# Two-layer transformer with adaptive norm, attention, Fourier mixing and gated feed-forward

A Trainium2 kernel in raw Bass, and a series of changes to it. Each change is traced through the code, then its result is given.

The sync engine streams 184 weight tiles through the two slots of `w_raw`, and the gpsimd engine splits each into `w_hi` and `w_lo`. The tensor engine multiplies activations, split the same way, by these halves in three matmuls per product, into PSUM banks that the scalar and vector engines empty. The scalar engine also loads rows of the adaptive-norm weights into the two slots of `ada_w`, where the vector engine reduces them to modulation vectors. The tensor, scalar and vector engines each run their own loop over `DEPTH` layers. Semaphores order the engines, and `Count` objects track most of the values that the waits of these three need, with `over` and `over_layers` rebasing them per trip.

## The inputs

The reference program's inputs, by name, type and shape:

~~~text
x_prompt: float32 [1, 128, 1024]
x_sample: float32 [1, 512, 1024]
cache_k: float32 [1, 2, 8, 128, 64]
cache_v: float32 [1, 2, 8, 128, 64]
c: float32 [1, 1024]
c_ctx: float32 [1024]
w_ada: float32 [2, 1024, 9216]
b_ada: float32 [2, 9216]
ln_g: float32 [2, 3, 1024]
ln_b: float32 [2, 3, 1024]
w_ff1_up: float32 [2, 1024, 5632]
w_ff1_down: float32 [2, 2816, 1024]
w_in: float32 [2, 1024, 4096]
rpb: float32 [2, 8, 15, 31]
w_fourier: float32 [2, 512, 1024]
w_na_out: float32 [2, 512, 1024]
w_out: float32 [2, 1024, 1024]
w_ff2_up: float32 [2, 1024, 5632]
w_ff2_down: float32 [2, 2816, 1024]
~~~

## The kernel

This version passes the check below. Parts that the changes do not touch are left out, as marked.

~~~python
import numpy as np
from contextlib import ExitStack
import concourse.bass as bass
from concourse import mybir
F32 = mybir.dt.float32
F32R = mybir.dt.float32r
BF16 = mybir.dt.bfloat16
ALU = mybir.AluOpType
ACT = mybir.ActivationFunctionType
AX_X = mybir.AxisListType.X
P = 128
D = 1024
KD = D // P
DEPTH = 2
LAT, CTX = 512, 128
T = LAT + CTX
HT = T // 2
FF = 2816
HEADS, HD = 8, 64
NA = HEADS * HD
GRID_W, ROWS = 64, LAT // 64
WIN = 16
ATTN_SCALE = HD ** -0.5
ALPHA = (2 * DEPTH) ** 0.25
LN_EPS = 1e-5
NEG = -1e30
GROUPS = (8, 8, 6)
QTILE = 16
QB = GRID_W // QTILE
WCOLS = 32
KEY0 = (0, 8, 24, 32)
VTILES = ((0, 1), (4, 5), (5, 6), (2, 3))
BIAS_KIND = (0, 1, 1, 2)
BIAS_OFF = (16, 8, 0)
TW = 48
RW = 64
SEGS = (((0, HT, 0),), ((HT, LAT, 0), (LAT, T, 1)))
ADA_SUB = 3 * KD
TILES = 92
USES = 264
FFN_USES, MIX_GATES = 44, 8
class Count:
    def __init__(self, sem, per_layer, first=0):
        self.sem, self.per_layer, self.first = sem, per_layer, first
        self.base, self.n = first, 0
    def at(self, back=0):
        return self.base + (self.n - back)
    def next(self, k=1):
        self.n += k
        return self.at()
def over(eng, trips, steps, body, met):
    met()
    kept = [(c, c.base, c.n) for c, _ in steps]
    with eng.Fori(0, trips) as i:
        for c, s in steps:
            c.base, c.n = eng.snap(c.at() + i * s), 0
        body(i)
        for c, s in steps:
            assert c.n == s, (c.sem, c.n, s)
    for (c, base, n), (_, s) in zip(kept, steps):
        c.base, c.n = base, n + trips * s
def over_layers(eng, counts, body):
    with eng.Fori(0, DEPTH) as layer:
        for c in counts:
            c.base, c.n = eng.snap(layer * c.per_layer + c.first), 0
        body(layer)
        for c in counts:
            assert c.n == c.per_layer, (c.sem, c.n, c.per_layer)
    for c in counts:
        c.base, c.n = c.first + DEPTH * c.per_layer, 0
def build(nc, a, debug=None):
    ctx = ExitStack()
    with ctx:
        def sb(name, shape, dt=F32):
            return ctx.enter_context(nc.sbuf_tensor(name, shape, dt))
        def sem(name):
            return ctx.enter_context(nc.semaphore(name))
        X = sb("X", [P, KD, T])
# ... lines 79 to 91 left out
        lnb = sb("lnb", [P, DEPTH * 3 * KD])
        bada = sb("bada", [P, (1 + DEPTH * 3) * ADA_SUB])
        mods = [sb(f"mods{s}", [P, 2, ADA_SUB]) for s in range(3)]
        acc4 = sb("acc4", [P, 2, 2])
        epsc = sb("epsc", [P, 1])
# ... lines 97 to 99 left out
        def at(name, off, shape, dt=F32):
            size = 4 * int(np.prod(shape[1:]))
            assert off + size <= zone_bytes, (name, off + size)
            return nc.alloc_sbuf_tensor_at(name, shape, dt, offset=z0 + off)
# ... lines 104 to 108 left out
        std = at("std", 46080, [P, 2, HT])
        u32 = at("u32", 48640, [P, 4, HT])
        craw = at("craw", 0, [P, 2, D])
        cst = at("cst", 8192, [P, 4, P])
# ... lines 113 to 117 left out
        V = at("V", 32768, [P, 9, 256])
        G = at("G", 41984, [P, 4, ROWS, TW])
# ... lines 120 to 122 left out
        PT = at("PT", 58880, [P, 3, 384])
# ... lines 124 to 141 left out
        psum = ctx.enter_context(nc.psum_tensor("psum", [P, 8, 512], F32))
        def bank(u, b, lo, hi, p0=0, p1=P):
            return psum[p0:p1, 2 * (u % 4) + b, lo:hi]
# ... lines 145 to 148 left out
        s_whi = sem("w_hi_done")
        s_wsplit = sem("w_split")
        s_wstart = sem("w_tile_started")
        s_aload = [sem(f"ada_loaded{s}") for s in range(2)]
        s_adone = sem("ada_chunk_done")
        s_csilu = sem("csilu_done")
        s_init = sem("constants_ready")
        s_full = sem("psum_full")
        s_free = sem("psum_free")
        s_func = sem("function_done")
        s_h = sem("hidden_ready")
        s_dve = sem("vector_step")
        s_mods = sem("mods_ready")
        s_u32 = sem("modulated")
        s_u = sem("u_ready")
        s_mean = sem("mean_ready")
        s_xc = sem("centred")
        s_sq = sem("squared")
        s_xn = sem("normed")
        s_y = sem("post_norm_done")
        s_att = sem("attention_inputs")
        s_max = sem("max_ready")
        s_cc = sem("cached_scores_copied")
        s_exp = sem("exp_done")
        s_o = sem("head_output_ready")
        s_p = sem("probs_ready")
        s_pt = sem("probs_transposed")
        s_ptc = sem("probs_copied")
        s_mix = sem("branch_inputs_split")
        s_mrg = sem("merged_split")
        s_kv = sem("kv_stored")
        s_out = sem("y_stored")
        def pool_met(s):
            nc.gpsimd.sem_inc(s_stands["pool"], 1)
        def pe_met():
            nc.tensor.sem_inc(s_stands["pe"], 1)
        def act_met():
            nc.scalar.sem_inc(s_stands["act"], 1)
        def dve_met():
            nc.vector.sem_inc(s_stands["dve"], 1)
        s_stands = {e: sem("wait_taken_" + e) for e in ("pool", "pe", "act", "dve")}
        block = ctx.enter_context(nc.Block())
        def make(which):
            per = dict(PER_LAYER)
            sems = dict(
                tile=s_wstart, use=s_free, full=s_full, func=s_func, h=s_h, mods=s_mods, u32=s_u32,
                u=s_u, mean=s_mean, xc=s_xc, sq=s_sq, xn=s_xn, y=s_y, att=s_att, max=s_max,
                cc=s_cc, exp=s_exp, p=s_p, pt=s_pt, ptc=s_ptc, o=s_o, mix=s_mix, mrg=s_mrg,
                kv=s_kv, ada=s_adone, dve=s_dve)
            first = dict(use=4, ada=ADA_SUB, mods=1, u=2 * KD, u32=2 * KD, dve=FIRST_DVE)
            return {k: Count(sems[k], per[k], first.get(k, 0)) for k in which}
        @block.sync
        def _(sp):
            for k in range(KD):
                sp.dma_start(X[:, k, :], a["xT"][k]).then_inc(s_x, 16)
            sp.dma_start(cst[:, :, :], a["dft_small"]).then_inc(s_cst, 16)
            sp.dma_start(ident[:, :], a["eye"]).then_inc(s_cst, 16)
            sp.dma_start(lng[:, :], a["lng"]).then_inc(s_cst, 16)
            sp.dma_start(lnb[:, :], a["lnb"]).then_inc(s_cst, 16)
            for s in range(2):
                sp.dma_start(w_raw[:, s, :, :], a["wstream"][s]).then_inc(s_wload[s], 16)
            for c in range(QTILE):
                for r in range(ROWS):
                    src = a["rpb"][:, ROWS - 1 - r:2 * ROWS - 1 - r, QTILE - 1 - c:QTILE - 1 - c + TW]
                    sp.dma_start(a["gath"][:, c * ROWS + r, :, :], src).then_inc(s_gath, 16)
            with sp.Fori(1, DEPTH * TILES // 2) as j:
                for s in range(2):
                    sp.wait_ge(s_wsplit, j * 2 + (s - 1))
                    sp.dma_start(w_raw[:, s, :, :], a["wstream"][j * 2 + s]).then_inc(s_wload[s], 16)
            sp.wait_ge(s_y, DEPTH * PER_LAYER["y"])
            for k in range(KD):
                sp.dma_start(a["yT"][k], X[:, k, :]).then_inc(s_out, 16)
            sp.wait_ge(s_out, 16 * KD)
        @block.gpsimd
        def _(pool):
            with pool.Fori(0, DEPTH * TILES // 2) as j:
                for s in range(2):
                    pool.wait_ge(s_wload[s], j * 16 + 16)
                    pool.wait_ge(s_wstart, j * 2 + s)
                    pool_met(s)
                    pool.tensor_scalar(w_hi[:, s, :, :], w_raw[:, s, :, :], 1.0, 0.0, ALU.mult,
                                       ALU.add).then_inc(s_whi, 1)
                    pool.wait_ge(s_whi, j * 2 + (s + 1))
                    pool.tensor_tensor(w_lo[:, s, :, :], w_raw[:, s, :, :],
                                       w_hi[:, s, :, :].bitcast(F32), ALU.subtract).then_inc(s_wsplit, 1)
        @block.tensor
        def _(pe):
            C = make("tile use full h u mean sq att p pt ptc o mix mrg".split())
            tile, use = C["tile"], C["use"]
            slot = [0]
            def products(out, left, right, first, last):
                (lh, ll), (rh, rl) = left, right
                pe.matmul(out, lh, rh, start=first, stop=False)
                pe.matmul(out, lh, rl, start=False, stop=False)
                return pe.matmul(out, ll, rh, start=False, stop=last)
            class Tiles:
                def __init__(self):
                    self.left = 0
                def block(self, n=1, as_moving=False):
                    if self.left == 0:
                        pe.wait_ge(s_wsplit, tile.at() + 1)
                        self.left, self.fresh = 16, True
                        self.s = slot[0]
                        slot[0] ^= 1
                    b = 16 - self.left
                    self.left -= n
                    view = [w[:, self.s, b:b + n, :] for w in (w_hi, w_lo)]
                    return view
                def started(self, mm):
                    if self.fresh:
                        mm.then_inc(s_wstart, 1)
                        tile.next()
                        self.fresh = False
            use_no = [0]
            def next_use():
                pe.wait_ge(s_free, use.at(3))
                use.next()
                use_no[0] += 1
                return use_no[0] - 1
            def all_evacuated():
                pe.wait_ge(s_free, use.at())
            def filled(mm):
                mm.then_inc(s_full, 1)
                C["full"].next()
            def stationary(tiles, outs, moving, nk):
                for k in range(nk):
                    wh, wl = tiles.block()
                    wh, wl = wh[:, 0, :], wl[:, 0, :]
                    for i, (out, mv) in enumerate(zip(outs, moving)):
                        rh, rl = mv(k)
                        m1 = pe.matmul(out, wh, rh, start=(k == 0), stop=False)
                        tiles.started(m1)
                        pe.matmul(out, wh, rl, start=False, stop=False)
                        mm = pe.matmul(out, wl, rh, start=False, stop=(k == nk - 1))
                return mm
            def half(th, tl, h):
                return lambda k: (th[:, k, h * HT:(h + 1) * HT], tl[:, k, h * HT:(h + 1) * HT])
            def norm():
                u = [next_use(), next_use()]
                pe.wait_ge(s_free, use.at(2))
                for h in range(2):
                    for k in range(KD):
                        mm = pe.matmul(bank(u[h], 0, 0, HT), ones[:, :], X[:, k, h * HT:(h + 1) * HT],
                                       start=(k == 0), stop=(k == KD - 1))
                    mm.then_inc(s_mean, 1)
                for h in range(2):
                    for k in range(KD):
                        pe.wait_ge(s_sq, C["sq"].next())
                        mm = pe.matmul(bank(u[h], 1, 0, HT), ones[:, :], sq[:, k, h * HT:(h + 1) * HT],
# ... lines 298 to 300 left out
            def down(nk, mh, ml, n0, n1, tiles):
                for n in range(n0, n1):
                    u = next_use()
                    mm = stationary(tiles, [bank(u, h, 0, HT) for h in range(2)],
                                    [half(mh, ml, h) for h in range(2)], nk)
                    filled(mm)
            def pairs(trips, tiles_per, uses_per, body, extra=()):
                assert tiles_per % 2 == 0 and uses_per % 4 == 0
                start = use_no[0]
                over(pe, trips, [(tile, tiles_per), (use, uses_per), (C["full"], uses_per)]
                     + list(extra), body, pe_met)
                use_no[0] = start + uses_per * trips
            def ffn():
                for size in GROUPS:
                    def up(i):
                        tiles = Tiles()
                        for m in range(2):
                            pair = tiles.block(16)
                            for h in range(2):
                                u = next_use()
                                for b in range(2):
                                    for k in range(KD):
                                        wh, wl = [w[:, b * KD + k, :] for w in pair]
                                        rh, rl = half(Uh, Ul, h)(k)
                                        out = bank(u, b, 0, HT)
                                        m1 = pe.matmul(out, wh, rh, start=(k == 0), stop=False)
                                        tiles.started(m1)
                                        pe.matmul(out, wh, rl, start=False, stop=False)
                                        mm = pe.matmul(out, wl, rh, start=False, stop=(k == KD - 1))
                                filled(mm)
                    pe.wait_ge(s_u, C["u"].at())
                    pairs(size // 2, 2, 4, up)
                    pe.wait_ge(s_h, C["h"].next(2 * size))
                    if size == 8:
                        pairs(2, 2, 4, lambda i: down(8, Hh, Hl, 0, 4, Tiles()))
                    else:
                        down(size, Hh, Hl, 0, KD, Tiles())
                norm()
                C["u"].next(2 * KD)
# ... lines 340 to 381 left out
            def token_major():
                wh, wl = [w.rearrange("p (k c) n -> p k (c n)", k=KD) for w in vf_tiles.block(16)]
                for t in range(T // P):
                    u = next_use()
                    for k in range(KD):
                        uh, ul = Uh[:, k, t * P:(t + 1) * P], Ul[:, k, t * P:(t + 1) * P]
                        out = bank(u, 0, 0, 256)
                        m1 = pe.matmul(out, uh, wh[:, k, :], start=(k == 0), stop=False)
                        vf_tiles.started(m1)
                        pe.matmul(out, uh, wl[:, k, :], start=False, stop=False)
                        mm = pe.matmul(out, ul, wh[:, k, :], start=False, stop=(k == KD - 1))
                    filled(mm)
# ... lines 394 to 429 left out
            def mixing():
                pe.wait_ge(s_u, C["u"].at())
                for hh in range(2):
                    att_half[0] = hh
                    tiles = Tiles()
                    for m in range(4):
                        u = next_use()
                        filled(stationary(tiles, [bank(u, h, 0, HT) for h in range(2)],
                                          [half(Uh, Ul, h) for h in range(2)], KD))
                    token_major()
                    all_evacuated()
                    pe.wait_ge(s_att, C["att"].next(64 if hh == 0 else 32))
                    attention()
                token_major()
                token_major()
                fourier()
                def gates(i):
                    tiles = Tiles()
                    for pair in range(2):
                        for m in range(2):
                            blk = tiles.block(16)
                            for h in range(2):
                                u = next_use()
                                for b in range(2):
                                    for k in range(KD):
                                        wh, wl = [w[:, b * KD + k, :] for w in blk]
                                        rh, rl = half(Uh, Ul, h)(k)
                                        out = bank(u, b, 0, HT)
                                        m1 = pe.matmul(out, wh, rh, start=(k == 0), stop=False)
                                        tiles.started(m1)
                                        pe.matmul(out, wh, rl, start=False, stop=False)
                                        mm = pe.matmul(out, wl, rh, start=False, stop=(k == KD - 1))
                                filled(mm)
                        blk = tiles.block(16)
                        for m in range(2):
                            for h in range(2):
                                u = next_use()
                                for b, src in enumerate(((Yh, Yl), (Oh, Ol))):
                                    for k in range(4):
                                        wh, wl = [w[:, m * 8 + b * 4 + k, :] for w in blk]
                                        rh, rl = half(*src, h)(k)
                                        out = bank(u, b, 0, HT)
                                        m1 = pe.matmul(out, wh, rh, start=(k == 0), stop=False)
                                        tiles.started(m1)
                                        pe.matmul(out, wh, rl, start=False, stop=False)
                                        mm = pe.matmul(out, wl, rh, start=False, stop=(k == 3))
                                filled(mm)
                pe.wait_ge(s_mix, C["mix"].next())
                pairs(2, 6, 16, gates)
                pe.wait_ge(s_mrg, C["mrg"].next())
                pairs(2, 2, 4, lambda i: down(KD, Mh, Ml, 0, 4, Tiles()))
                norm()
                C["u"].next(2 * KD)
            def layer(l):
                use_no[0] = 0
                ffn()
                mixing()
                ffn()
                assert slot[0] == 0 and use_no[0] == USES
            pe.wait_ge(s_init, 3)
            pe.wait_ge(s_cst, 64)
            over_layers(pe, list(C.values()), layer)
        @block.scalar
        def _(act):
            C = make("use full func mods u32 u xc sq xn y att max cc exp pt ptc o ada kv".split())
            use = C["use"]
            def load_ada(chunk, s):
                act.dma_start(ada_w[:, s, :], a["ada"][chunk]).then_inc(s_aload[s], 16)
            def ada_pair():
                for s in (1, 0):
                    c = act.snap(C["ada"].at())
                    act.wait_ge(s_adone, c)
                    load_ada(c + 1, s)
                    C["ada"].next()
            def modulate(h, m):
                for k in range(KD):
                    act.wait_ge(s_y, C["y"].next())
                    act.wait_ge(s_u, C["u"].at() + (h * KD + k - 3))
                    for lo, hi, v in SEGS[h]:
                        i = act.activation(u32[:, k % 4, lo - h * HT:hi - h * HT], X[:, k, lo:hi], ACT.Identity,
                                           bias=m[:, v, k:k + 1], scale=m[:, v, KD + k:KD + k + 1])
                    i.then_inc(s_u32, 1)
                    C["u32"].next()
            def norm(l, s, nxt):
                for h in range(2):
                    for k in range(KD):
                        act.wait_ge(s_xc, C["xc"].next())
                        act.activation(sq[:, k, h * HT:(h + 1) * HT], X[:, k, h * HT:(h + 1) * HT],
                                       ACT.Square).then_inc(s_sq, 1)
                        C["sq"].next()
                for h in range(2):
                    act.wait_ge(s_full, C["full"].next())
                    act.activation(std[:, h, :], bank(use_no[0] + h, 1, 0, HT), ACT.Sqrt,
                                   bias=epsc[:, 0:1]).then_inc(s_func, 1)
                    C["func"].next()
                use.next(2)
                use_no[0] += 2
                act.wait_ge(s_mods, C["mods"].next())
                for h in range(2):
                    for k in range(KD):
                        act.wait_ge(s_xn, C["xn"].next())
                        act_met()
                        col = act.snap(l * (3 * KD) + (s * KD + k))
                        act.activation(X[:, k, h * HT:(h + 1) * HT], X[:, k, h * HT:(h + 1) * HT], ACT.Identity,
                                       bias=lnb[:, bass.ds(col, 1)], scale=lng[:, bass.ds(col, 1)]).then_inc(s_y, 1)
                    modulate(h, nxt)
                C["u"].next(2 * KD)
            use_no = [0]
            def skip(n):
                use.next(n)
                C["full"].next(n)
                use_no[0] += n
            def ffn(l, s):
                for size in GROUPS:
                    def up(i):
                        for _ in range(4):
                            u = use_no[0]
                            act.wait_ge(s_full, C["full"].next())
                            act.wait_ge(s_free, use.at(1))
                            act.activation(sg[:, u % 2, :], bank(u, 1, 0, HT), ACT.Silu).then_inc(s_func, 1)
                            C["func"].next()
                            use.next()
                            use_no[0] += 1
                        ada_pair()
                    start = use_no[0]
                    over(act, size // 2, [(use, 4), (C["full"], 4), (C["func"], 4), (C["ada"], 2)], up, act_met)
                    use_no[0] = start + 2 * size
                    skip(KD)
                ada_pair()
                norm(l, s, mods[(s + 1) % 3])
            def attention(hh):
                units = [(h, j) for h in range(4) for j in range(QB)] + [(h, QB) for h in range(4)]
# ... lines 562 to 586 left out
            def mixing(l):
                for hh in range(2):
                    if hh == 0:
                        act.wait_ge(s_gath, 16 * P)
                    act.wait_ge(s_free, use.at(-1))
                    srcs = [(G[:, :, :, :], a["gath_lh"][l * 2 + hh]), (V[:, 8, :], a["cv"][l * 2 + hh])]
                    if hh == 0:
                        srcs += [(ckT[:, :, :], a["ck"][l]), (mask[:, :, :], a["mask"])]
                    for dst, src in srcs:
                        act.dma_start(dst, src).then_inc(s_att, 16)
                        C["att"].next(16)
                    skip(4)
                    for t in range(5):
                        act.wait_ge(s_full, C["full"].next())
                        if t < 3:
                            i = act.activation(V[0:64, 4 + t, :], bank(use_no[0], 0, 0, 256, 64, 128), ACT.Copy)
                        if 0 < t < 4:
                            i = act.activation(V[64:128, 3 + t, :], bank(use_no[0], 0, 0, 256, 0, 64), ACT.Copy)
                        if t < 4:
                            i.then_inc(s_func, 1)
                            C["func"].next()
                        use.next()
                        use_no[0] += 1
                    ada_pair()
                    ada_pair()
                    act.wait_ge(s_free, use.at())
                    act.dma_start(a["new_k"][l * 2 + hh], kT[:, :, LAT:T]).then_inc(s_kv, 16)
                    act.dma_start(a["new_v"][l * 2 + hh], V[:, 7, :]).then_inc(s_kv, 16)
                    C["kv"].next(32)
                    attention(hh)
                skip(10)
                skip(14)
                def gates(i):
                    for pair in range(2):
                        for m in range(2):
                            for h in range(2):
                                u = use_no[0]
                                act.wait_ge(s_full, C["full"].next())
                                act.wait_ge(s_free, use.at(3))
                                for b in range(2):
                                    q = act.activation(sig[:, m * 2 + h, b, :], bank(u, b, 0, HT), ACT.Sigmoid)
                                q.then_inc(s_func, 1)
                                C["func"].next()
                                use.next()
                                use_no[0] += 1
                        skip(4)
                        for _ in range(1 + pair):
                            ada_pair()
                start = use_no[0]
                over(act, 2, [(use, 16), (C["full"], 16), (C["func"], 8), (C["ada"], 6)], gates, act_met)
                use_no[0] = start + 32
                over(act, 2, [(C["ada"], 2)], lambda i: ada_pair(), act_met)
                skip(KD)
                norm(l, 1, mods[2])
            def layer(l):
                use_no[0] = 0
                ffn(l, 0)
                mixing(l)
                ffn(l, 2)
            act.dma_start(craw[:, 0, :], a["c"].partition_broadcast(P)).then_inc(s_csilu, 16)
            act.dma_start(craw[:, 1, :], a["c_ctx"].partition_broadcast(P)).then_inc(s_csilu, 16)
            act.dma_start(bada[:, :], a["bada"]).then_inc(s_csilu, 16)
            load_ada(0, 0)
            act.wait_ge(s_csilu, 48)
            act.activation(csilu[:, :, :], craw[:, :, :], ACT.Silu).then_inc(s_csilu, 16)
            with act.Fori(0, ADA_SUB // 2) as i:
                for s in (1, 0):
                    act.wait_ge(s_adone, i * 2 + (1 - s))
                    load_ada(i * 2 + (2 - s), s)
            act.wait_ge(s_mods, 1)
            act.wait_ge(s_x, 16 * KD)
            for h in range(2):
                for k in range(KD):
                    if h * KD + k >= 4:
                        act.wait_ge(s_u, h * KD + k - 3)
                    for lo, hi, v in SEGS[h]:
                        i = act.activation(u32[:, k % 4, lo - h * HT:hi - h * HT], X[:, k, lo:hi], ACT.Identity,
                                           bias=mods[0][:, v, k:k + 1], scale=mods[0][:, v, KD + k:KD + k + 1])
                    i.then_inc(s_u32, 1)
            over_layers(act, list(C.values()), layer)
            act.wait_ge(s_kv, DEPTH * PER_LAYER["kv"])
            act.wait_ge(s_aload[0], ((1 + DEPTH * 3) * ADA_SUB // 2 + 1) * 16)
        @block.vector
        def _(dve):
            C = make("use full func h mods u32 u mean xc xn att kv max cc exp p pt o mix mrg ada dve".split())
            use = C["use"]
            use_no = [0]
            def link(i):
                i.then_inc(s_dve, 1)
                dve.wait_ge(s_dve, C["dve"].next())
            def mark(i, name):
                i.then_inc(C[name].sem, 1)
                C[name].next()
            def free(i):
                i.then_inc(s_free, 1)
                use.next()
                use_no[0] += 1
            def ada_pair(target, where, loaded, at=None):
                for s in range(2):
                    dve.wait_ge(s_aload[s], loaded)
                    link(dve.tensor_tensor_reduce(junk[:, :], ada_w[:, s, :], csilu[:, 0, :], 1.0, 0.0, ALU.mult,
                                                  ALU.add, acc4[:, 0, s:s + 1]))
                    i = dve.tensor_tensor_reduce(junk[:, :], ada_w[:, s, :], csilu[:, 1, :], 1.0, 0.0,
                                                 ALU.mult, ALU.add, acc4[:, 1, s:s + 1])
                    i.then_inc(s_adone, 1)
                    C["ada"].next()
                    dve.wait_ge(s_adone, C["ada"].at())
                link(dve.tensor_copy(target[:, :, bass.ds(where, 2)], acc4[:, :, :]))
            def finish_mods(m, q, half_gate):
                for v in range(2):
                    link(dve.tensor_tensor(m[:, v, :], m[:, v, :], bada[:, bass.ds(q * ADA_SUB, ADA_SUB)], ALU.add))
                if half_gate:
                    link(dve.tensor_scalar(m[:, :, KD:2 * KD], m[:, :, KD:2 * KD], 1.0, None, ALU.add))
                    i = dve.tensor_scalar(m[:, :, 2 * KD:], m[:, :, 2 * KD:], 0.5, None, ALU.mult)
                else:
                    i = dve.tensor_scalar(m[:, :, KD:2 * KD], m[:, :, KD:2 * KD], 1.0, None, ALU.add)
                mark(i, "mods")
                dve.wait_ge(s_mods, C["mods"].at())
            def split_u():
                for h in range(2):
                    for k in range(KD):
                        dve.wait_ge(s_u32, C["u32"].next())
                        cols = slice(h * HT, (h + 1) * HT)
                        link(dve.tensor_copy(Uh[:, k, cols], u32[:, k % 4, :]))
                        mark(dve.tensor_tensor(Ul[:, k, cols], u32[:, k % 4, :], Uh[:, k, cols].bitcast(F32),
                                               ALU.subtract), "u")
            def scale_x():
                dve.wait_ge(s_u, C["u"].at())
                link(dve.tensor_scalar(X[:, :, :], X[:, :, :], ALPHA, None, ALU.mult))
# ... lines 716 to 732 left out
            def down(m, n_of, count):
                for n in range(count):
                    u = use_no[0]
                    dve.wait_ge(s_full, C["full"].next())
                    dve.wait_ge(s_free, use.at())
                    for h in range(2):
                        for lo, hi, v in SEGS[h]:
                            x = X[:, bass.ds(n_of(n), 1), lo:hi].rearrange("p a n -> p (a n)")
                            g = m[:, v, bass.ds(n_of(n) + 2 * KD, 1)]
                            i = dve.scalar_tensor_tensor(x, bank(u, h, lo - h * HT, hi - h * HT), g, x,
                                                         ALU.mult, ALU.add)
                    free(i)
            def down_loop(m):
                start = use_no[0]
                over(dve, 2, [(use, 4), (C["full"], 4)], lambda i: down(m, lambda n: i * 4 + n, 4),
                     dve_met)
                use_no[0] = start + KD
            def ffn(l, s):
                nxt = (s + 1) % 3
                scale_x()
                base = C["ada"].n
                chunk = 0
                for size in GROUPS:
                    def up(i):
                        for m in range(2):
                            for h in range(2):
                                u = use_no[0]
                                b = u % 2
                                dve.wait_ge(s_func, C["func"].next())
                                C["full"].next()
                                free(dve.tensor_tensor(hf[:, b, :], sg[:, b, :], bank(u, 0, 0, HT), ALU.mult))
                                dve.wait_ge(s_free, use.at())
                                at = bass.ds(i * 2 + m, 1)
                                hh, hl = [t[:, at, h * HT:(h + 1) * HT].rearrange("p a n -> p (a n)")
                                          for t in (Hh, Hl)]
                                link(dve.tensor_copy(hh, hf[:, b, :]))
                                mark(dve.tensor_tensor(hl, hf[:, b, :], hh.bitcast(F32), ALU.subtract), "h")
                        ada_pair(mods[nxt], i * 2 + chunk, loads(l, base + chunk, i))
                    start = use_no[0]
                    over(dve, size // 2, [(use, 4), (C["full"], 4), (C["func"], 4), (C["h"], 4), (C["ada"], 2),
                                          (C["dve"], 4 + 3)], up, dve_met)
                    use_no[0] = start + 2 * size
                    chunk += size
                    if size == 8:
                        down_loop(mods[s])
                    else:
                        down(mods[s], lambda n: n, KD)
                ada_pair(mods[nxt], chunk, loads(l, base + chunk, 0))
                norm(mods[nxt], l * 3 + (s + 1), nxt != 1)
            def loads(l, chunk, i):
                return (l * (3 * ADA_SUB) + (i * 2 + (ADA_SUB + chunk + 2))) * 8
            def attention(hh):
                units = [(h, j) for h in range(4) for j in range(QB)] + [(h, QB) for h in range(4)]
# ... lines 786 to 822 left out
            def split_from(src, hi, lo):
                link(dve.tensor_copy(hi, src))
                return dve.tensor_tensor(lo, src, hi.bitcast(F32), ALU.subtract)
            def mixing(l):
                scale_x()
                base = C["ada"].n
                chunk = 0
                for hh in range(2):
# ... lines 831 to 845 left out
                    for _ in range(2):
                        ada_pair(mods[2], chunk, loads(l, base + chunk, 0))
                        chunk += 2
                    dve.wait_ge(s_att, C["att"].next(64 if hh == 0 else 32))
# ... lines 850 to 882 left out
                def gates(i):
                    for pair in range(2):
                        for _ in range(4):
                            dve.wait_ge(s_func, C["func"].next())
                            C["full"].next()
                            dve.wait_ge(s_free, use.at())
                            dve.sem_inc(s_free, 1)
                            use.next()
                            use_no[0] += 1
# ... lines 892 to 902 left out
                        if pair == 0:
                            ada_pair(mods[2], i * 6 + chunk, loads(l, base + chunk, i * 3))
                        else:
                            for e in (2, 4):
                                ada_pair(mods[2], i * 6 + (chunk + e), loads(l, base + chunk + e, i * 3))
                start = use_no[0]
                over(dve, 2, [(use, 16), (C["full"], 16), (C["func"], 8), (C["ada"], 6), (C["dve"], 8 + 9)], gates,
                     dve_met)
                use_no[0] = start + 32
# ... lines 912 to 914 left out
                dve.wait_ge(s_mrg, C["mrg"].at())
                over(dve, 2, [(C["ada"], 2), (C["dve"], 3)],
                     lambda i: ada_pair(mods[2], i * 2 + chunk, loads(l, base + chunk, i)), dve_met)
                down_loop(mods[1])
                norm(mods[2], l * 3 + 2, True)
            def layer(l):
                use_no[0] = 0
                ffn(l, 0)
                mixing(l)
                ffn(l, 2)
# ... lines 925 to 935 left out
            dve.wait_ge(s_csilu, 64)
            over(dve, ADA_SUB // 2, [(C["ada"], 2), (C["dve"], 3)],
                 lambda i: ada_pair(mods[0], i * 2, i * 16 + 16), dve_met)
            finish_mods(mods[0], 0, True)
            split_u()
            assert C["dve"].n == FIRST_DVE, C["dve"].n
            over_layers(dve, list(C.values()), layer)
NORMS = 3 * 2 * KD
UNITS = HEADS * (QB + 1)
PER_LAYER = dict(
    tile=TILES, use=USES, full=USES, func=118, h=88, mods=3, u32=NORMS, u=NORMS, mean=6, xc=NORMS, sq=NORMS,
    xn=NORMS, y=NORMS, att=96, max=UNITS, cc=UNITS - HEADS, exp=UNITS, p=UNITS, pt=UNITS, ptc=UNITS, o=UNITS,
    mix=1, mrg=1, kv=64, ada=3 * ADA_SUB, dve=423)
FIRST_DVE = 55
def block(w, k, m):
    return w[k * P:(k + 1) * P, m * P:(m + 1) * P]
def weight_stream(w):
# ... lines 953 to 958 left out
    def blocks(bs):
        for i in range(0, len(bs), 16):
            tiles.append(np.stack(bs[i:i + 16], axis=1))
    def ffn(up, dn):
        first = 0
        for size in GROUPS:
            for m in range(first, first + size):
                blocks([block(up, k, c) for c in (m, FF // P + m) for k in range(KD)])
            blocks([block(dn, k, n) for n in range(KD) for k in range(first, first + size)])
            first += size
    def columns(wi, lo):
        tiles.append(wi[:, lo:lo + 256].reshape(KD, P, 256).transpose(1, 0, 2).reshape(P, 16, P))
# ... lines 971 to 989 left out
def window_masks():
    out = np.zeros((P, 3, WCOLS, ROWS), np.float32)
    for kind, j in ((0, 0), (1, 1), (2, 3)):
        for c in range(QTILE):
            first = min(max(QTILE * j + c - WIN // 2, 0), GRID_W - WIN)
            for t in range(WCOLS):
                if not first <= KEY0[j] + t < first + WIN:
                    out[c * ROWS:(c + 1) * ROWS, kind, t, :] = NEG
    return out.reshape(P, 3, WCOLS * ROWS)
def small_waves():
    ang = 2 * np.pi / P * (np.outer(np.arange(P), np.arange(P)) % P)
    return np.stack([np.cos(ang), -np.sin(ang), np.cos(ang) / P, np.sin(ang) / P], axis=1).astype(np.float32)
OUTS = {"yT": (KD, P, T), "new_k": (2 * DEPTH, P, 2, P), "new_v": (2 * DEPTH, P, 256)}
def arrays_of(x):
# ... lines 1004 to 1006 left out
    cv = x["cache_v"][0].reshape(DEPTH, 2, 4, P, HD).transpose(0, 1, 3, 2, 4).reshape(2 * DEPTH, P, 256)
    ada = x["w_ada"].transpose(0, 2, 1).reshape(DEPTH * 3 * ADA_SUB, P, D)
    bada = x["b_ada"].reshape(DEPTH * 3 * ADA_SUB, P)
    return {
        "xT": np.ascontiguousarray(tokens.T).reshape(KD, P, T),
        "c": x["c"][0], "c_ctx": x["c_ctx"],
        "wstream": weight_stream(x),
        "ada": np.concatenate([ada, np.zeros((ADA_SUB + 1, P, D), np.float32)]),
        "bada": np.ascontiguousarray(np.concatenate([bada, np.zeros((ADA_SUB, P), np.float32)]).T),
        "lng": np.ascontiguousarray(x["ln_g"].reshape(DEPTH * 3 * KD, P).T),
        "lnb": np.ascontiguousarray(x["ln_b"].reshape(DEPTH * 3 * KD, P).T),
# ... lines 1018 to 1021 left out
def program(arrays):
    from concourse import bacc
    nc = bacc.Bacc("TRN2", target_bir_lowering=False, num_devices=1)
    a = {n: nc.dram_tensor("in_" + n, v.shape, F32, kind="ExternalInput").ap() for n, v in arrays.items()}
    for n, shape in OUTS.items():
        a[n] = nc.dram_tensor(n, shape, F32, kind="ExternalOutput").ap()
    a["gath"] = nc.dram_tensor("gath", (DEPTH * HEADS, P, ROWS, TW), F32, kind="Internal").ap()
    a["gath_lh"] = a["gath"].rearrange("(q h) p r t -> q p h r t", h=4)
    build(nc, a)
    return nc
def outputs_of(r):
    y = np.asarray(r["yT"]).reshape(D, T).T
    y_s = y[:LAT].reshape(GRID_W, ROWS, D).transpose(1, 0, 2).reshape(1, LAT, D)
    y_p = y[LAT:].reshape(1, CTX, D)
    nk = np.asarray(r["new_k"]).reshape(DEPTH, 2, 2, HD, 2, P).transpose(0, 1, 4, 2, 5, 3)
    nv = np.asarray(r["new_v"]).reshape(DEPTH, 2, P, 4, HD).transpose(0, 1, 3, 2, 4)
    shape = (1, DEPTH, HEADS, P, HD)
    return tuple(np.ascontiguousarray(v) for v in (y_p, y_s, nk.reshape(shape), nv.reshape(shape)))
def kernel(**inputs):
    from concourse.bass_utils import run_bass_kernel_spmd
    arrays = arrays_of({n: np.asarray(v) for n, v in inputs.items()})
    arrays = {n: np.ascontiguousarray(v) for n, v in arrays.items()}
    r = run_bass_kernel_spmd(program(arrays), [{"in_" + n: v for n, v in arrays.items()}], core_ids=[0])
    return outputs_of(r.results[0])
~~~

## The check

Each version is built for the chip and then run in the instruction-level simulator with its race detector on. The run must end, and the outputs must be finite and agree with the reference within bounds. A version can fail by a data race (a PSUM bank conflict among them), a semaphore race, a deadlock, NaN or inf, wrong values, a read of memory that it has not written, or a refusal by the build. The simulator fills memory that was never written with NaN and refuses most reads of bytes that still belong to an earlier tile.

## Change 1, to the kernel above

~~~diff
--- before.py
+++ after.py
@@ -195,7 +195,7 @@
                 u=s_u, mean=s_mean, xc=s_xc, sq=s_sq, xn=s_xn, y=s_y, att=s_att, max=s_max,
                 cc=s_cc, exp=s_exp, p=s_p, pt=s_pt, ptc=s_ptc, o=s_o, mix=s_mix, mrg=s_mrg,
                 kv=s_kv, ada=s_adone, dve=s_dve)
-            first = dict(use=4, ada=ADA_SUB, mods=1, u=2 * KD, u32=2 * KD, dve=FIRST_DVE)
+            first = dict(use=4, tile=1, ada=ADA_SUB, mods=1, u=2 * KD, u32=2 * KD, dve=FIRST_DVE)
             return {k: Count(sems[k], per[k], first.get(k, 0)) for k in which}
         @block.sync
         def _(sp):
@@ -224,7 +224,7 @@
             with pool.Fori(0, DEPTH * TILES // 2) as j:
                 for s in range(2):
                     pool.wait_ge(s_wload[s], j * 16 + 16)
-                    pool.wait_ge(s_wstart, j * 2 + s)
+                    pool.wait_ge(s_wstart, j * 2 + (s + 1))
                     pool_met(s)
                     pool.tensor_scalar(w_hi[:, s, :, :], w_raw[:, s, :, :], 1.0, 0.0, ALU.mult,
                                        ALU.add).then_inc(s_whi, 1)
@@ -246,7 +246,7 @@
                     self.left = 0
                 def block(self, n=1, as_moving=False):
                     if self.left == 0:
-                        pe.wait_ge(s_wsplit, tile.at() + 1)
+                        pe.wait_ge(s_wsplit, tile.at())
                         self.left, self.fresh = 16, True
                         self.s = slot[0]
                         slot[0] ^= 1
@@ -486,6 +486,7 @@
                 mixing()
                 ffn()
                 assert slot[0] == 0 and use_no[0] == USES
+            pe.sem_inc(s_wstart, 1)
             pe.wait_ge(s_init, 3)
             pe.wait_ge(s_cst, 64)
             over_layers(pe, list(C.values()), layer)
~~~

The change starts the `tile` count at 1, adds one opening `pe.sem_inc(s_wstart, 1)`, raises the pool's `s_wstart` wait by one, and drops the `+ 1` from the tensor engine's `s_wsplit` wait. Two things are to be checked: whether the pool rewrites a slot of `w_hi` and `w_lo` only after its last matmul has read it, and whether `tile.at()` still names the tile about to be read.

The pool writes tile `2j + s` into slot `s`, which last held tile `2j + s - 2`. `s_wstart` holds 1 from `pe.sem_inc(s_wstart, 1)` plus 1 for every tile whose first matmul has run `mm.then_inc(s_wstart, 1)`. The wait `j * 2 + (s + 1)` thus asks for `2j + s` started tiles. For tile 2 the value is 3, so tiles 0 and 1 have each completed a first matmul. The Trainium skill, page "TensorE: Matmul & The Clock Gate", states that matmuls complete in program order. Tile 0's matmuls all precede tile 1's first, so slot 0 has been read. Tile 0 needs the value 1, and the opening increment stands before every tensor-engine wait.

`over_layers` sets `tile.base` to `layer * 92 + 1`, and `over` rebases from `c.at()`, so the 1 is kept. Before tile n of a layer, `tile.at()` is `92 * layer + n + 1`. Each tile adds 1 to `s_wsplit` on its `w_lo` subtract, which follows the wait on `s_whi`. The awaited count therefore includes the tile about to be read.

Verdict: it passes the check.

Result: the version passed the check.

## Change 2, to the kernel above

~~~diff
--- before.py
+++ after.py
@@ -646,13 +646,16 @@
             act.dma_start(craw[:, 0, :], a["c"].partition_broadcast(P)).then_inc(s_csilu, 16)
             act.dma_start(craw[:, 1, :], a["c_ctx"].partition_broadcast(P)).then_inc(s_csilu, 16)
             act.dma_start(bada[:, :], a["bada"]).then_inc(s_csilu, 16)
-            load_ada(0, 0)
+            for s in range(2):
+                load_ada(s, s)
             act.wait_ge(s_csilu, 48)
             act.activation(csilu[:, :, :], craw[:, :, :], ACT.Silu).then_inc(s_csilu, 16)
-            with act.Fori(0, ADA_SUB // 2) as i:
-                for s in (1, 0):
-                    act.wait_ge(s_adone, i * 2 + (1 - s))
-                    load_ada(i * 2 + (2 - s), s)
+            with act.Fori(1, ADA_SUB // 2) as i:
+                for s in range(2):
+                    act.wait_ge(s_adone, i * 2 + (s - 1))
+                    load_ada(i * 2 + s, s)
+            act.wait_ge(s_adone, ADA_SUB - 1)
+            load_ada(ADA_SUB, 0)
             act.wait_ge(s_mods, 1)
             act.wait_ge(s_x, 16 * KD)
             for h in range(2):
~~~

The change issues the first two `load_ada` transfers before the `s_csilu` wait, runs the loop from 1 with slots in order 0, 1, and loads chunk `ADA_SUB` after the loop. Two things are to be checked: whether each `s_adone` wait covers the last read of the `ada_w` slot being reloaded, and whether every chunk reaches the slot and `s_aload` count that `ada_pair` on the vector engine expects.

In the vector engine's `ada_pair`, the first reduce of a chunk is waited for by `link`, and the second carries `i.then_inc(s_adone, 1)`. `s_adone` at c + 1 thus means both reads of chunk c are complete. Chunk c replaces chunk c - 2 in its slot, so its load needs `s_adone` at c - 1. In the loop, chunk `2i` waits for `2i - 1` and chunk `2i + 1` waits for `2i`. Chunk 24 waits for 23. Chunks 0 and 1 are the first contents of their slots. Every reload follows the last read.

`ADA_SUB` is 24. Slot 0 receives chunks 0, 2, up to 24, and slot 1 receives 1, 3, up to 23, each once. Load number i + 1 of slot s is chunk `2i + s`, and trip i of the vector loop waits for `i * 16 + 16`, which is that load.

The scalar engine's `ada_pair` then starts at count 24, loading chunk 25 into slot 1. The vector engine's first layer pair waits for `loads(0, 0, 0)`, 26 * 8 = 208, or 13 loads per slot: chunks 24 and 25.

Verdict: it passes the check.

Result: the version passed the check.

## Change 3, on top of change 2

~~~diff
--- before.py
+++ after.py
@@ -195,7 +195,7 @@
                 u=s_u, mean=s_mean, xc=s_xc, sq=s_sq, xn=s_xn, y=s_y, att=s_att, max=s_max,
                 cc=s_cc, exp=s_exp, p=s_p, pt=s_pt, ptc=s_ptc, o=s_o, mix=s_mix, mrg=s_mrg,
                 kv=s_kv, ada=s_adone, dve=s_dve)
-            first = dict(use=4, ada=ADA_SUB, mods=1, u=2 * KD, u32=2 * KD, dve=FIRST_DVE)
+            first = dict(use=4, tile=1, ada=ADA_SUB, mods=1, u=2 * KD, u32=2 * KD, dve=FIRST_DVE)
             return {k: Count(sems[k], per[k], first.get(k, 0)) for k in which}
         @block.sync
         def _(sp):
@@ -224,7 +224,7 @@
             with pool.Fori(0, DEPTH * TILES // 2) as j:
                 for s in range(2):
                     pool.wait_ge(s_wload[s], j * 16 + 16)
-                    pool.wait_ge(s_wstart, j * 2 + s)
+                    pool.wait_ge(s_wstart, j * 2 + (s + 1))
                     pool_met(s)
                     pool.tensor_scalar(w_hi[:, s, :, :], w_raw[:, s, :, :], 1.0, 0.0, ALU.mult,
                                        ALU.add).then_inc(s_whi, 1)
@@ -246,7 +246,7 @@
                     self.left = 0
                 def block(self, n=1, as_moving=False):
                     if self.left == 0:
-                        pe.wait_ge(s_wsplit, tile.at() + 1)
+                        pe.wait_ge(s_wsplit, tile.at())
                         self.left, self.fresh = 16, True
                         self.s = slot[0]
                         slot[0] ^= 1
@@ -486,6 +486,7 @@
                 mixing()
                 ffn()
                 assert slot[0] == 0 and use_no[0] == USES
+            pe.sem_inc(s_wstart, 1)
             pe.wait_ge(s_init, 3)
             pe.wait_ge(s_cst, 64)
             over_layers(pe, list(C.values()), layer)
~~~

The change starts the `tile` count at 1, lets the tensor engine increment `s_wstart` once before its first waits, and shifts the pool's `s_wstart` wait and the `s_wsplit` wait in `block` to match. Two things are to be checked: whether the `s_wsplit` wait covers the split of the tile being read, and whether the pool's wait still implies that the slot's previous tile is finished.

`make` gives `tile` a first value of 1, and `over_layers` sets its base to `layer * 92 + 1`. `tile.next()` runs once per tile, in `started`, so before tile n of a layer `tile.at()` equals `92 * layer + n + 1`. The pool adds 1 to `s_wsplit` per tile, on the `w_lo` subtract, after waiting on `s_whi` for its own `w_hi` write. `pe.wait_ge(s_wsplit, tile.at())` therefore returns only when both halves of the tile being read are written. The first tile needs 1.

The opening `pe.sem_inc(s_wstart, 1)` stands ahead of `pe.wait_ge(s_init, 3)`, so `s_wstart` reaches 1 without the pool. The pool's `s_wstart` wait for tile t is t + 1, and for tile 0 that increment alone meets it. Of the t + 1, the remaining t come from first matmuls of tiles 0 to t - 1. The Trainium skill, page "TensorE: Matmul & The Clock Gate", says matmuls finish in program order. With tile t - 1's first one finished, all matmuls of tile t - 2, the slot's previous tile, have finished.

Verdict: it passes the check.

Result: the version passed the check.

## Change 4, to the kernel above

~~~diff
--- before.py
+++ after.py
@@ -486,6 +486,7 @@
                 mixing()
                 ffn()
                 assert slot[0] == 0 and use_no[0] == USES
+            pe.sem_inc(s_wstart, 1)
             pe.wait_ge(s_init, 3)
             pe.wait_ge(s_cst, 64)
             over_layers(pe, list(C.values()), layer)
~~~

The change adds one `pe.sem_inc(s_wstart, 1)` before the tensor engine's first waits and leaves every wait and count as it was. Two things are to be checked: whether the `s_wsplit` wait in `block` still holds each tile's matmuls until its split is written, and whether the pool's wait at `j * 2 + s` means that the matmuls on the slot's previous tile have finished.

`tile` still starts at 0 and is advanced only by `tile.next()` in `started`, so before tile n of the first layer `tile.at() + 1` is n + 1. The pool adds 1 to `s_wsplit` per tile, after both halves are written. The added increment touches neither side, and this wait still holds the matmuls until their tile is split.

`s_wstart` now holds 1 before any matmul. For tile 2 (`j` = 1, `s` = 0) the pool waits for 2. The opening increment gives 1, and the first matmul of tile 0, through `mm.then_inc(s_wstart, 1)`, gives the second. The other wait, `s_wload[0]` at 32, is met by the load of tile 2, which waits for tile 0's split and for no matmul.

In `up`, tile 0 feeds 2 * 2 * 8 * 3 = 96 matmuls, and only the first carries the increment. The second, `pe.matmul(out, wh, rl, start=False, stop=False)`, still reads `w_hi` in slot 0. Nothing orders it before the pool's `tensor_scalar` into `w_hi[:, s, :, :]`. Tile 2's values can replace tile 0's while they are being multiplied, which is a write-after-read race.

Verdict: it fails with a data race.

Result: the version failed with a data race.

~~~text
RaceCondition: Single-core race (core 0)
WRITE(w_hi) without proper synchronization with prior op READ(w_hi) which is PE instruction #2, but this WRITE is only synchronized with PE instructions through #1.
Prior Instruction I-340 :  PE Matmult out=[dt.float32@psum_set:[[4096, 128], [1, 320]]] in=[dt.float32r@Ul_set:[[5120, 128], [1, 320]], dt.float32r@w_hi_set:[[4096, 128], [1, 128]]] start_tensor_calc=False stop_tensor_calc=False tile_size=(128, 128) tile_position=(0, 0) 
[cut]
~~~

## Change 5, on top of change 1

~~~diff
--- before.py
+++ after.py
@@ -224,7 +224,7 @@
             with pool.Fori(0, DEPTH * TILES // 2) as j:
                 for s in range(2):
                     pool.wait_ge(s_wload[s], j * 16 + 16)
-                    pool.wait_ge(s_wstart, j * 2 + (s + 1))
+                    pool.wait_ge(s_wstart, j * 2 + s)
                     pool_met(s)
                     pool.tensor_scalar(w_hi[:, s, :, :], w_raw[:, s, :, :], 1.0, 0.0, ALU.mult,
                                        ALU.add).then_inc(s_whi, 1)
@@ -486,7 +486,6 @@
                 mixing()
                 ffn()
                 assert slot[0] == 0 and use_no[0] == USES
-            pe.sem_inc(s_wstart, 1)
             pe.wait_ge(s_init, 3)
             pe.wait_ge(s_cst, 64)
             over_layers(pe, list(C.values()), layer)
~~~

The change returns the pool's `s_wstart` wait to `j * 2 + s` and removes the opening `pe.sem_inc(s_wstart, 1)`, while `tile` still starts at 1 and `block` still waits for `tile.at()`. Two things are to be checked: whether the pool's wait matches the number of started tiles that frees its slot, and whether `tile.at()` is the `s_wsplit` value for the tile about to be read.

With the opening increment gone, `s_wstart` starts at 0 and rises by 1 with each tile's first matmul, through `mm.then_inc(s_wstart, 1)`. The pool's wait for tile t = `j * 2 + s` is t. Tile 0 passes at 0, tile 1 needs tile 0 started, and tile 2 needs tiles 0 and 1 started. The Trainium skill, page "TensorE: Matmul & The Clock Gate", states that matmuls complete in program order. A completed first matmul of tile t - 1 therefore puts every read of tile t - 2 behind it, and that tile is the one in the slot being rewritten.

`first` gives `tile` the value 1, and `over_layers` makes its base `layer * 92 + 1`. The value is a count inside `Count` and needs no matching semaphore increment. Before tile n of a layer, `tile.at()` is `92 * layer + n + 1`, the `s_wsplit` total once that tile's `w_lo` subtract is done. At the start, the pool splits tile 0 with no help from the tensor engine, `s_wsplit` becomes 1, and the wait for 1 passes.

Verdict: it passes the check.

Result: the version passed the check.
